# A change to a kernel

A Trainium2 kernel in Tile. Each change is traced through the code before it is run; then its result is given, and at the end why.

## The inputs

From the reference program:

~~~python
D_MODEL = 1024
BATCH = 1
SEQ = 1024
DEPTH = 1
ATT_GROUPS = ((128, 1), (512, 4), (2048, 16))
ATT_HEADS_PER_GROUP = 8
ATT_HEAD_DIM = 64
N_ATT_HEADS = len(ATT_GROUPS) * ATT_HEADS_PER_GROUP
ATT_QKV = N_ATT_HEADS * ATT_HEAD_DIM
ATT_WIDTH = ATT_HEADS_PER_GROUP * ATT_HEAD_DIM
ALIBI_MAX_EXP = 8.0
NEG_INF = -1e30
HGRN_EXPAND = 128
HGRN_HEADS = D_MODEL // HGRN_EXPAND
HGRN_KEY = HGRN_EXPAND
HGRN_VAL = D_MODEL // HGRN_HEADS
HGRN_FDIM = HGRN_HEADS * HGRN_KEY
HGRN_WIDTH = HGRN_HEADS * HGRN_VAL
HGRN_CHUNK = 64
D_FF = ((8 * D_MODEL + 3 * 256 - 1) // (3 * 256)) * 256
DEEPNORM_ALPHA = (2.0 * DEPTH) ** 0.25
DEEPNORM_BETA = (8.0 * DEPTH) ** -0.25
LN_EPS = 1e-5
RMS_EPS = 1e-6
IN_SPLITS = (ATT_QKV, ATT_QKV, ATT_QKV,
             HGRN_FDIM, HGRN_FDIM, HGRN_FDIM,
             HGRN_WIDTH, HGRN_WIDTH,
             D_MODEL, D_MODEL)
IN_COL_SCALE = (1.0, 1.0, DEEPNORM_BETA, 1.0, 1.0, 1.0, DEEPNORM_BETA, 1.0, 1.0, 1.0)
def setup_inputs(seed: int = 0) -> dict:
    key = jax.random.key(seed)
    ks = jax.random.split(key, 20)
    f32 = jnp.float32
    def nrm(k, shape, scale):
        return jax.random.normal(k, shape, f32) * scale
    x = nrm(ks[0], (BATCH, SEQ, D_MODEL), 1.0)
    ln_in_g = 1.0 + nrm(ks[1], (D_MODEL,), 0.02)
    ln_in_b = nrm(ks[2], (D_MODEL,), 0.02)
    piece_keys = jax.random.split(ks[3], len(IN_SPLITS))
    w_in = jnp.concatenate(
        [nrm(pk, (DEPTH, D_MODEL, c), (D_MODEL ** -0.5) * sc)
         for pk, c, sc in zip(piece_keys, IN_SPLITS, IN_COL_SCALE)], axis=-1)
    hgrn_lb = nrm(ks[4], (2, DEPTH + 1, HGRN_FDIM), 0.1)
    hgrn_norm_g = 1.0 + nrm(ks[5], (DEPTH, HGRN_VAL), 0.02)
    w_att_up = nrm(ks[6], (DEPTH, ATT_WIDTH, D_MODEL), ATT_WIDTH ** -0.5)
    w_hgrn_up = nrm(ks[7], (DEPTH, HGRN_WIDTH, D_MODEL), HGRN_WIDTH ** -0.5)
    w_o = nrm(ks[8], (DEPTH, D_MODEL, D_MODEL), (D_MODEL ** -0.5) * DEEPNORM_BETA)
    ln1_g = 1.0 + nrm(ks[9], (DEPTH, D_MODEL), 0.02)
    ln1_b = nrm(ks[10], (DEPTH, D_MODEL), 0.02)
    w_ffn_in = nrm(ks[11], (DEPTH, D_MODEL, 2 * D_FF), (D_MODEL ** -0.5) * DEEPNORM_BETA)
    w_ffn_out = nrm(ks[12], (DEPTH, D_FF, D_MODEL), (D_FF ** -0.5) * DEEPNORM_BETA)
    ln2_g = 1.0 + nrm(ks[13], (DEPTH, D_MODEL), 0.02)
    ln2_b = nrm(ks[14], (DEPTH, D_MODEL), 0.02)
    return {"x": x, "ln_in_g": ln_in_g, "ln_in_b": ln_in_b, "w_in": w_in,
            "hgrn_lb": hgrn_lb, "hgrn_norm_g": hgrn_norm_g,
            "w_att_up": w_att_up, "w_hgrn_up": w_hgrn_up, "w_o": w_o,
            "ln1_g": ln1_g, "ln1_b": ln1_b, "w_ffn_in": w_ffn_in, "w_ffn_out": w_ffn_out,
            "ln2_g": ln2_g, "ln2_b": ln2_b}
def setup_inputs(seed=0):
    import zlib
    import numpy as np
    out = dict(_drawn_inputs(seed))
    spreads = {}
    factors = {'hgrn_lb': 8.0,
     'hgrn_norm_g': 23.431,
     'ln1_g': 7.75,
     'ln1_b': 7.914,
     'ln2_g': 20.715,
     'ln2_b': 21.707,
     'w_att_up': 4.952}
    for name, (base, spread) in spreads.items():
        noise = np.random.default_rng([zlib.crc32(name.encode()), seed]).standard_normal(out[name].shape)
        drawn = base * np.exp(spread * noise) if base else spread * noise
        out[name] = __import__('jax').numpy.asarray(drawn.astype(out[name].dtype))
    for name, factor in factors.items():
        out[name] = (out[name] * factor).astype(out[name].dtype)
    return out
~~~

## The kernel

This version passes the check below. Parts that the changes do not touch are left out, as marked.

~~~python
import math
from contextlib import ExitStack
import numpy as np
import concourse.bass as bass
import concourse.tile as tile
from concourse import mybir
from concourse._compat import with_exitstack
F32 = mybir.dt.float32
F32R = mybir.dt.float32r
I32 = mybir.dt.int32
AF = mybir.ActivationFunctionType
OP = mybir.AluOpType
AX = mybir.AxisListType
PSUM = bass.MemoryType.PSUM
DRAM = bass.MemoryType.DRAM
D = 1024
T = 1024
KT = D // 128
HALF = 512
COLS = 11776
D_FF = 2816
NF = D_FF // 128
ALPHA = 2.0 ** 0.25
LN_EPS = 1e-5
RMS_EPS = 1e-6
NEG = -1e30
AQ, AK, AV = 0, 1536, 3072
HQ, HF, HB, HI, HG = 4608, 5632, 6656, 7680, 8704
GA, GH = 9728, 10752
QSCALE = 64 ** -0.5
CQ = 0.5 * 128 ** -0.5
SLOPES = [float(np.float32(2.0) ** np.float32(-8.0 * n / 24)) for n in range(1, 25)]
# ... lines 33 to 59 left out
        same = il[:, None] == (c // 64)[None]
# ... lines 61 to 65 left out
CST_PAD = 160
SMT_PAD = 832
TABW = 128 * 5 + 64 + 256 + 384 + 256 + 192
class Block:
    evac_ahead = 1000
    def __init__(self, ctx, tc, x, ln_in_g, ln_in_b, w_in, hgrn_lb, hgrn_norm_g, w_att_up, w_hgrn_up,
# ... lines 72 to 75 left out
        self.w_in, self.lbw, self.ng = w_in[0], hgrn_lb, hgrn_norm_g[0]
        self.wa, self.wr, self.wo = w_att_up[0], w_hgrn_up[0], w_o[0]
        self.wfi, self.wfo, self.tabs, self.out = w_ffn_in[0], w_ffn_out[0], tabs, out[0]
        self.dbg = dbg or {}
        nc = self.nc
        self.npj = 0
        self.issued = {}
        self.psum = ctx.enter_context(tc.tile_pool(name="psum", bufs=1, space=PSUM))
        self.cst = ctx.enter_context(tc.tile_pool(name="cst", bufs=1))
        self.tiny = ctx.enter_context(tc.tile_pool(name="tiny", bufs=1))
        self.pad(self.cst, CST_PAD)
        self.wpool = self.pool("wp", "right")
        self.wp = self.wpool.__enter__()
        dram = ctx.enter_context(tc.tile_pool(name="dram", bufs=1, space=DRAM))
        def scratch(name, n):
            if name in self.dbg:
                return [self.dbg[name][i] for i in range(n)]
            return [dram.tile([128, 1024], F32, name=f"{name}{i}") for i in range(n)]
# ... lines 94 to 99 left out
        self.hg_d = [{n: dram.tile([128, T], F32, name=f"hg{h}{n}") for n in ("t0", "t1", "q", "v", "g")}
                     for h in range(8)]
        self.at_d = [{(k, g): dram.tile([128, T], F32, name=f"at{j}{k}{g}") for k in "qkv" for g in range(3)}
                     for j in range(4)]
        self.td = [dram.tile([128, 4, HALF], F32, name=f"td{i}") for i in range(3)]
        self.gd = {p: dram.tile([128, NF // 2, HALF], F32, name=f"gd{p}") for p in range(1, 8)}
        self.consts()
    def pad(self, pool, n):
        if n:
            self.nc.gpsimd.memset(pool.tile([128, n // 4], F32, name=f"pad{n}"), 0.0)
    def ps_pj(self, i=None):
        if i is None:
            self.npj += 1
            i = self.npj
        return self.psum.tile([128, HALF], F32, tag=f"pj{i % 4}", name="pj", bufs=1)
    def ps_sd(self):
        return self.psum.tile([128, HALF], F32, tag="sd", name="sd", bufs=4)
    def consts(self):
        nc, cst = self.nc, self.cst
        tb = cst.tile([128, 384], F32, name="tabs_sb")
        nc.scalar.dma_start(tb[:, 0:128], self.tabs[:, 0:128])
        def rest():
            nc.scalar.dma_start(tb[:, 128:192], self.tabs[:, 640:704])
            nc.scalar.dma_start(tb[:, 192:384], self.tabs[:, 1600:TABW])
        self.rest = rest
        o = 0
        def take(n):
            nonlocal o
            v = tb[:, o:o + n]
            o += n
            return v
# ... lines 131 to 134 left out
        self.mhalf = cst.tile([128, 8], F32, name="mhalf")
        nc.vector.memset(self.mhalf, -0.5)
    def columns(self, pool):
        nc = self.nc
        rows = pool.tile([128, 128], F32, name="vrows")
        at, r = {}, 0
# ... lines 141 to 147 left out
        a, b = self.cst.tile([128, 32], F32, name="vc"), self.cst1.tile([128, 33], F32, name="vc1")
# ... lines 149 to 152 left out
    def vec_bcast(self, pool, src, name):
        t = pool.tile([128, D], F32, name=name)
        self.nc.scalar.dma_start(t, bass.AP(tensor=src.tensor, offset=src.offset, ap=[[0, 128], [1, D]]))
        return t
    def stats(self, pool, y, tag):
        nc = self.nc
        st = self.tiny.tile([128, 2, 6], F32, name=f"bn{tag}", tag="bnst", bufs=3)
        for j in range(2):
            nc.vector.bn_stats(st[:, j, :], y[:, HALF * j:HALF * (j + 1)])
        mv = self.tiny.tile([128, 4], F32, name=f"mv{tag}", tag="bnmv", bufs=3)
        self.rstd(mv, st)
        return mv
    def rstd(self, mv, st):
        nc = self.nc
        nc.vector.bn_aggr(mv[:, 0:2], st)
        nc.vector.tensor_scalar(mv[:, 2:3], mv[:, 1:2], LN_EPS, None, op0=OP.add)
        nc.gpsimd.tensor_tensor(mv[:, 2:3], mv[:, 2:3], self.mhalf[:, 0:1], OP.pow)
    def split(self, hi, lo, src, eng_hi="act", eng_lo="pool", key=None):
        nc = self.nc
        if eng_hi == "act":
            nc.scalar.copy(hi, src)
        else:
            nc.vector.tensor_copy(hi, src)
        e = nc.gpsimd if eng_lo == "pool" else nc.vector
        ins = e.tensor_sub(lo, src, hi.bitcast(F32))
        if key:
            self.ordered(key, ins)
    def ordered(self, key, ins):
        last = self.issued.get(key)
        if last is not None:
            self.tc.add_manual_dep(ins.ins, last, mybir.DependencyInfo(
                mybir.DependencyClass.NoSync, mybir.DependencyReason.DATA), reason=f"order of {key}")
        self.issued[key] = ins.ins.name
        return ins
    gone = None
    def left(self, ins):
        self.gone = ins.ins.name
    def behind(self, ins):
        if self.gone is not None:
            self.tc.add_manual_dep(ins.ins, self.gone, mybir.DependencyInfo(
                mybir.DependencyClass.NoSync, mybir.DependencyReason.DATA), reason="order behind an evacuation")
    def queued(self, dst, src):
        self.ordered("loads", self.nc.sync.dma_start(dst, src))
    def granules(self, pool=None, bufs=4):
        p = pool or self.wp
        return [p.tile([128, 4, 128], F32R, name=n, tag=n, bufs=bufs) for n in ("w_hi", "w_lo")]
    def weights(self, w, r0, nk, c0, pool=None, bufs=2):
        nc, wp = self.nc, pool or self.wp
        raw = self.wraw.tile([128, nk, 128], F32, name="w_raw", tag="wraw", bufs=bufs)
        nc.sync.dma_start(raw, w[r0:r0 + 128 * nk, c0:c0 + 128].rearrange("(k p) c -> p k c", p=128))
        out = []
        for k0 in range(0, nk, 4):
            hi, lo = self.granules(pool)
            self.split(hi, lo, raw[:, k0:k0 + 4, :])
            out += [(hi[:, k, :], lo[:, k, :]) for k in range(4)]
        return out
    def mm3(self, ps, whi, wlo, xhi, xlo, first, last, **kw):
        nc = self.nc
        nc.tensor.matmul(ps, whi, xhi, start=first, stop=False, **kw)
        nc.tensor.matmul(ps, whi, xlo, start=False, stop=False, **kw)
        nc.tensor.matmul(ps, wlo, xhi, start=False, stop=last, **kw)
    def project(self, w, nk, c0, xhi, xlo, evac):
        self.project_many([(w, nk, c0, evac, self.weights(w, 0, nk, c0))], xhi, xlo)
    def project_many(self, jobs, xhi, xlo):
        for h in range(2):
            s = slice(HALF * h, HALF * (h + 1))
            for _, nk, _, evac, ws in jobs:
                ps = self.ps_pj()
                for k, (hi, lo) in enumerate(ws):
                    self.mm3(ps, hi, lo, xhi[:, k, s], xlo[:, k, s], k == 0, k == nk - 1)
                with self.tc.high_priority(offset=self.evac_ahead):
                    evac(h, ps)
    def normalise(self, pool, y, x, mv):
        nc = self.nc
        nc.vector.scalar_tensor_tensor(mv[:, 3:4], mv[:, 0:1], -1.0, mv[:, 2:3], op0=OP.mult, op1=OP.mult)
        nc.scalar.activation(y, x, AF.Identity, bias=mv[:, 3:4], scale=mv[:, 2:3])
    def transposed(self, pool, n, q, g, b, v=None, bufs=2, on_act=(1, 3, 6)):
# ... lines 230 to 234 left out
        if v is None:
            v = pool.tile([128, 4, 128], F32, name="tsv", tag="tsv", bufs=bufs)
# ... lines 237 to 244 left out
    def phase0(self, pool):
        nc, kept, rest = self.nc, [], []
        def hold(n):
            t = pool.tile([128, D], F32, name=n, tag="xt", bufs=7)
            return t, [t[:, HALF * i:HALF * (i + 1)].rearrange("p (k c) -> p k c", k=4) for i in range(2)]
        xs = []
        def load():
            tt = len(xs)
            if tt < 8:
                xs.append(hold("xt"))
                for h in range(2 if tt == 0 else 1):
                    s = slice(HALF * h, HALF * (h + 1)) if tt == 0 else slice(0, D)
                    nc.sync.dma_start(xs[tt][0][:, s], self.x[128 * tt:128 * (tt + 1), s])
        for tt in range(8):
            for _ in range(4 if tt == 0 else 1):
# ... lines 260 to 270 left out
            def put(name, v, c=c):
                hi, lo = self.xb[name]
                self.split(hi[:, :, c], lo[:, :, c], v, eng_lo="dve")
            if tt < 4:
                v = [self.half3("v11"), self.half3("v21") if tt == 0 else
                     pool.tile([128, 4, 128], F32, name=f"v21{tt}")]
# ... lines 277 to 300 left out
    def residual(self, pool, vecs):
        nc = self.nc
        g, b = self.ln["in"]
        gb, bb = self.vec_bcast(vecs, g, "ginb"), self.vec_bcast(vecs, b, "binb")
        for tt in range(8):
            a = pool.tile([128, D], F32, name="a0", tag="st", bufs=4)
            nc.sync.dma_start(a, self.ah_d[tt])
            nc.vector.scalar_tensor_tensor(a, a, ALPHA, gb, op0=OP.mult, op1=OP.mult)
            nc.vector.scalar_tensor_tensor(a, bb, ALPHA, a, op0=OP.mult, op1=OP.add)
            nc.scalar.dma_start(self.ahs_d[tt], a)
            yield
    @staticmethod
    def order_src(ps, g, kind):
        if g == 0:
            return ps
        if g == 1 and kind != "q":
            return ps.rearrange("p (s r) -> p r s", r=4)
        return ps.rearrange("p (u i r) -> p r i u", i=4, r=4)
    @staticmethod
    def order_dst(t, g, kind):
        if g == 0:
            return t
        if g == 1 and kind != "q":
            return t.rearrange("p (r s) -> p r s", r=4)
        return t.rearrange("p (r i u) -> p r i u", r=4, i=4)
    def plain(self, dst, g=0, kind="v"):
        nc = self.nc
        def evac(l, ps, add):
            t = self.evh()
            o, s = self.order_dst(t, g, kind), self.order_src(ps, g, kind)
            if add is None:
                nc.scalar.copy(o, s)
            else:
                self.left(nc.vector.tensor_tensor(o, self.order_src(add, g, kind), s, OP.add))
            nc.sync.dma_start(dst[:, HALF * l:HALF * (l + 1)], t)
        return evac
    def tanhs(self, dst):
        nc = self.nc
        def evac(l, ps, add):
            t = self.evh()
            if add is not None:
                self.left(nc.vector.tensor_add(t, add, ps))
            nc.scalar.activation(t, ps if add is None else t, AF.Tanh, scale=0.5)
            nc.sync.dma_start(dst[:, HALF * l:HALF * (l + 1)], t)
        return evac
    def silu2(self, dst):
        nc = self.nc
        def evac(l, ps, add):
            t, x = self.evh(), ps
            if add is not None:
                x = add
                nc.vector.tensor_add(x, add, ps)
            nc.scalar.activation(t, x, AF.Tanh, scale=0.5)
            self.left(nc.vector.scalar_tensor_tensor(t, t, 1.0, x, op0=OP.add, op1=OP.mult))
            nc.sync.dma_start(dst[:, HALF * l:HALF * (l + 1)], t)
        return evac
# ... lines 357 to 374 left out
    ORDER = (1, 2, 6, 5, 7, 3, 4)
    def block(self, n, g, name):
        t = self.blk.tile([128, 4, 128], F32, name=f"w{name}", tag=f"{name}{g}", bufs=1)
        c, r = self.cols[4 * n + 2 * g + int(name[1]) - 1], HALF * (int(name[2]) - 1)
        self.nc.sync.dma_start(t, self.w_in[r:r + HALF, c:c + 128].rearrange("(k p) c -> p k c", p=128))
        return t
    def stream(self, tiles):
# ... lines 382 to 384 left out
        after = {6: "a11", 7: "a21", 3: "a12", 4: "a22"}
        A = [{b: self.block(0, g, b) for b in ("a11", "a12", "a21", "a22")} for g in range(2)]
        state = [{}, {}]
        ready = {}
        def early(n):
            return tc.high_priority(offset=self.evac_ahead if n else 0)
        def sums(i):
            if i >= len(seq):
                return
            n, g, p = seq[i]
            a = A[g]
            with early(n):
                if p == 6:
                    a["s1"] = self.blk.tile([128, 4, 128], F32, name="ws1", tag=f"s1{g}", bufs=1)
                    self.behind(nc.vector.tensor_add(a["s1"], a["a21"], a["a22"]))
                    nc.gpsimd.tensor_sub(a["a21"], a["a11"], a["a21"])
                    nc.vector.tensor_sub(a["a11"], a["s1"], a["a11"])
                    a["s3"], a["s2"] = a["a21"], a["a11"]
                elif p == 3:
                    self.behind(nc.vector.tensor_sub(a["a12"], a["a12"], a["s2"]))
                    a["s4"] = a["a12"]
        def prep(i):
            if i >= len(seq):
                return
            n, g, p = seq[i]
            with early(n):
                ready[i] = self.granules()
                self.split(*ready[i], A[g][self.PRODUCTS[p][0]])
            if p in after and 4 * n + 4 < len(tiles):
                A[g][after[p]] = self.block(n + 1, g, after[p])
        def bank(n, g, b):
            return self.ps_pj(2 * g + (n + b) % 2)
        def keep(ps, tag):
            t = self.ws.tile([128, HALF], F32, name="wkeep", tag=tag, bufs=1)
            nc.scalar.copy(t, ps)
            return t
# ... lines 421 to 455 left out
    def slot(self, n, name, shape=(T,), dt=F32):
        t = self.slp.tile([128, T], F32, name=name, tag=f"s{n}", bufs=1)[:, :int(np.prod(shape))]
        if len(shape) == 2:
            t = t.rearrange("p (a b) -> p a b", b=shape[1])
        elif len(shape) == 3:
            t = t.rearrange("p (a b c) -> p a b c", b=shape[1], c=shape[2])
        return t
    def half(self, name):
        return self.sm.tile([128, HALF], F32, name=name, tag="half", bufs=5)
    def evh(self):
        return self.evp.tile([128, HALF], F32, name="evh", tag="evh", bufs=3)
    def half3(self, name):
        return self.half(name).rearrange("p (k c) -> p k c", k=4)
    def fetch(self, n, name, src, halves=False):
        t = self.slot(n, name)
        if halves:
            for h in range(2):
                self.nc.sync.dma_start(t.rearrange("p (r h x) -> p h r x", r=4, h=2)[:, h],
                                       src[:, HALF * h:HALF * (h + 1)].rearrange("p (r x) -> p r x", r=4))
        else:
            self.nc.sync.dma_start(t, src)
        return t
    def turned(self, dst, cols):
        nc = self.nc
        for b in range(2):
            ps = self.ps_sd()
            for k in range(4):
                nc.tensor.transpose(ps[:, 128 * k:128 * (k + 1)], cols(4 * b + k), self.ident)
            nc.scalar.copy(dst[:, 4 * b:4 * b + 4, :], ps.rearrange("p (k d) -> p k d", k=4))
        return dst
    def att_small(self, n, w=8):
        return self.smt.tile([128, 2, w], F32, name=n, tag=n, bufs=1)
    def ttr(self, o, ps, bi, m):
        self.nc.vector.tensor_tensor_reduce(o, ps, bi, 1.0, -3e38, OP.add, OP.max, m)
    def att_bias(self, j, g):
        c0, c1 = ((0, 256), (256, 640), (640, 896))[g]
        n, two = c1 - c0, [self.half("bias") for _ in range(2 if g == 1 else 1)]
        out = [two[hd][:, 0:n] if g == 1 else two[0][:, n * hd:n * hd + n] for hd in range(2)]
        for hd, t in enumerate(out):
            self.nc.sync.dma_start(t, self.tabs[:, 704 + c0:704 + c1])
            self.nc.gpsimd.tensor_scalar(t, t, 8.0 * SLOPES[8 * g + 2 * j + hd], None, op0=OP.mult)
        return out
    def copied(self, i, o, s):
        if i % 2:
            self.nc.scalar.copy(o, s)
        else:
            self.nc.vector.tensor_copy(o, s)
    HD = (slice(0, 64), slice(64, 128))
    FAR = [(s, 128, s, 0) for s in (2, 3, 4, 5, 8)] + [(2, 640, 5, 640), (3, 640, 8, 640), (4, 640, 9, 0)]
    def att_pre(self, j):
        d = self.at_d[j]
        return self.fetch(0, "q1", d["q", 1], True), self.fetch(1, "k1", d["k", 1], True)
    def att_far(self, j, qk):
        nc, ident, HD, d = self.nc, self.ident, self.HD, self.at_d[j]
        M1, M2, M12, LB = (self.att_small(n) for n in ("M1", "M2", "M12", "LB"))
        NL = self.smt.tile([128, 2, 2, 8], F32, name="NL", tag="NL", bufs=1)
# ... lines 512 to 515 left out
        tiles = {n: self.slot(n, "pf") for n in (2, 3, 4, 5, 8)}
        tiles[9] = self.smt.tile([128, 256], F32, name="pf", tag="pf", bufs=1)
        nc.gpsimd.memset(LB, 0.0)
        def P1(r, hd):
            s, o = self.FAR[2 * r + hd][:2]
            return tiles[s][:, o:o + 384]
        def P2(r, hd):
            s1, _, s, o = self.FAR[2 * r + hd]
            if s1 != s:
                return tiles[s][:, o:o + 256].rearrange("p (e c) -> p e c", e=2)
            return tiles[s][:, 0:1024].rearrange("p (e c) -> p e c", e=2)[:, :, 0:128]
# ... lines 527 to 578 left out
        def turn1(r):
            for hd in range(2):
                ps, p = self.ps_sd(), P1(r, hd)
                for n in range(3):
                    nc.tensor.transpose(ps[:, 128 * n:128 * n + 128], p[:, 128 * n:128 * n + 128], ident)
                self.copied(hd, p, ps[:, 0:384])
        def turn2(r0):
            for hd in range(2):
                ps = self.ps_sd().rearrange("p (r e c) -> p r e c", r=2, e=2)
                for r in range(2):
                    for e in range(2):
                        nc.tensor.transpose(ps[:, r, e], P2(r0 + r, hd)[:, e], ident)
                for r in range(2):
                    self.copied(hd, P2(r0 + r, hd), ps[:, r])
# ... lines 593 to 604 left out
        O = [self.ps_sd(), self.ps_sd()]
# ... lines 606 to 622 left out
        OL = self.slot(7, "ol")
# ... lines 624 to 628 left out
    def to_rows0(self, perm, src):
# ... lines 630 to 636 left out
        for n, name in enumerate(("N12r", "L12r")):
            tmp = self.sm.tile([128, 2, 8, 8], F32, name="xtmp", tag="xtmp", bufs=1)
# ... lines 639 to 644 left out
    def near_pre(self, j):
        return (self.fetch(1, "q0", self.at_d[j]["q", 0]), self.fetch(2, "k0", self.at_d[j]["k", 0]),
                self.att_bias(j, 0))
    def att_near(self, j, pre):
# ... lines 649 to 654 left out
        P = []
        def rows(tt, hd):
            w = P[tt // 2][:, hd, tt % 2, :]
            if tt:
                return ((slice(0, 128), w),)
            return (slice(64, 128), w[64:128, 128:256]), (slice(0, 64), w[0:64, 0:128])
# ... lines 661 to 693 left out
        V = self.turned(v.rearrange("p (k d) -> p k d", k=8), lambda kt: v[:, 128 * kt:128 * kt + 128])
# ... lines 695 to 704 left out
        RB = self.slot(1, "rb", (8, 2, 64))
# ... lines 706 to 712 left out
        def tile(tt, hd):
            return P[tt // 2][:, hd, tt % 2, :]
# ... lines 715 to 724 left out
        RL = [self.ps_sd(), self.ps_sd()]
# ... lines 726 to 728 left out
        O = [self.ps_sd(), self.ps_sd()]
# ... lines 730 to 749 left out
    def hgrn_setup(self):
        nc, cst = self.nc, self.cst1
        l = self.lbraw.rearrange("p (a b c) -> p a b c", a=2, b=2)
        m = cst.tile([128, 2, 8], F32, name="lbm")
# ... lines 754 to 760 left out
        self.ga = cst.tile([128, 2, 8], F32, name="ga")
        self.gb = cst.tile([128, 2, 8], F32, name="gb")
        self.gna = cst.tile([128, 2, 8], F32, name="gna")
# ... lines 764 to 766 left out
        self.ngc = cst.tile([128, 1], F32, name="ngc")
        nc.vector.tensor_scalar(self.ngc, self.ngraw, 0.5, None, op0=OP.mult)
        self.d1 = {}
        for n in (64, 66):
            d = cst.tile([128, 8, n], F32, name=f"d1{n}")
# ... lines 772 to 774 left out
        self.amx = cst.tile([128, 4, 128], F32, name="amx")
        self.amy = cst.tile([128, 4, 64], F32, name="amy")
        nc.gpsimd.memset(self.amx, 0.0)
        nc.gpsimd.memset(self.amy, 0.0)
    def hgrn_pre(self, h):
        return {n: self.fetch(s, n, self.hg_d[h][n]) for s, n in ((1, "t0"), (0, "q"), (3, "t1"))}
    def hgrn_dir(self, h, d, st):
# ... lines 782 to 785 left out
        A = st["fa"][:, HALF * d:HALF * d + HALF].rearrange("p (c i) -> p c i", i=64)
        B = self.slot(7 + d, "fb", (8, 66))
# ... lines 788 to 798 left out
        def scan(f, n, rev):
            f = f.rearrange("p c i -> p (c i)")
            f = f[:, ::-1] if rev else f
            nc.vector.tensor_tensor_scan(f, f, self.d1[n], 0.0, op0=OP.mult, op1=OP.add)
# ... lines 803 to 806 left out
        R = B[:, :, 1:65]
# ... lines 808 to 818 left out
        dec = st["dec", d] = self.smt.tile([128, 2, 8], F32, name="dec", tag="dec", bufs=4)
        nc.gpsimd.tensor_copy(dec[:, 0, :], A[:, :, 63 if d == 0 else 0])
        nc.gpsimd.tensor_copy(dec[:, 1, :], B[:, :, 0 if d == 0 else 65])
    def hgrn_keys(self, st, d):
        nc, out = self.nc, []
        for b in (0, 1) if d == 0 else (1, 0):
            pt, kT = self.ps_sd(), self.half3("hkT")
            for k in range(4):
                nc.tensor.transpose(pt[:, 128 * k:128 * (k + 1)], st["ki", d][:, 4 * b + k, :], self.ident)
            nc.scalar.copy(kT, pt.rearrange("p (k c) -> p k c", k=4))
            out.append(kT)
        return out
    def hgrn_states(self, st, d, kT, vT):
        nc, dec = self.nc, st["dec", d]
        S = self.slot(6 + d, "hS", (8, 128))
        cs = list(range(8)) if d == 0 else list(range(7, -1, -1))
        E = None
        for b in range(2):
# ... lines 837 to 841 left out
            for jj, c in enumerate(part):
# ... lines 843 to 846 left out
                En = self.sm.tile([128, 128], F32, name="hR", tag="hR", bufs=3)
# ... lines 848 to 852 left out
                E = En
        return S
    def hgrn_scores(self, st, b):
        nc = self.nc
        px = self.ps_sd().rearrange("p (k c) -> p k c", k=4)
        py = self.ps_sd()[:, :256].rearrange("p (k c) -> p k c", k=4)
        N_, F_ = slice(0, 64), slice(64, 128)
# ... lines 860 to 875 left out
    def hgrn_out(self, st, b, am, vT, S):
# ... lines 877 to 887 left out
        ss = self.smt.tile([128, 4], F32, name="hss", tag="hss", bufs=2)
        sq, on = self.half3("hsq"), self.half3("hon")
# ... lines 890 to 895 left out
    def hgrn_side(self, h, st):
# ... lines 897 to 909 left out
        S = {0: self.hgrn_states(st, 0, k0, vT)}
# ... lines 911 to 916 left out
        on = [self.hgrn_out(st, b, am[b], vT, S) for b in range(2)]
# ... lines 918 to 925 left out
    def pool(self, name, side="left"):
        return self.tc.tile_pool(name=name, bufs=1, side=side, reuse_waits="tile")
    def load_split(self, pool, src, hi, lo):
        raw = pool.tile([128, T], F32, name="st_raw", tag="st", bufs=4)
        self.nc.sync.dma_start(raw, src)
        self.split(hi, lo, raw)
    def phase1(self):
        tiles, units = self.tiles()
        blkpool, wspool, xpool = (self.pool(n, "right") for n in ("blk", "ws1", "xT"))
        self.blk, self.ws, xp = (z.__enter__() for z in (blkpool, wspool, xpool))
        self.xb = {n: [xp.tile([128, 4, HALF], F32R, name=f"x{n}{z}") for z in ("hi", "lo")]
# ... lines 937 to 954 left out
        for k in work:
            there = k or there
            if now:
                wait -= 1
                if wait <= 0:
                    w = next(now, None)
                    if w is None:
                        now = None
                    free = free or w is None or w < 0
                    wait = abs(w or 0)
            if units and there >= units[0][0]:
                n, i, fetch, rest = units[0]
                if free and pre is None:
                    pre = fetch(i)
                if now is None:
                    now, wait, free = rest(i, pre), 1, False
                    pre, units = None, units[1:]
            elif not units and not now:
                if late < 0:
                    pass
                elif late == 0:
# ... lines 976 to 978 left out
                    self.ah, self.al = (ap.tile([128, 4, T], F32R, name=z) for z in ("att_hi", "att_lo"))
                    rs = self.residual(self.sp, self.evp)
                elif late % 3 == 2:
                    next(rs, None)
                elif late % 6 == 4 and late <= 22:
                    i = late // 6
                    self.load_split(self.sp, self.att_d[i], self.ah[:, i, :], self.al[:, i, :])
                late += 1
        assert late > 23, late
        for z in (resp, xpool, wspool, blkpool):
            z.__exit__(None, None, None)
    def wo_chunk(self, hl, c):
        nc, wp = self.nc, self.wp
        hi, lo = hl
        raw = self.wraw.tile([128, KT, 128], F32, name="w_raw", tag="wraw", bufs=2)
        nc.sync.dma_start(raw, self.wo[:, 128 * c:128 * c + 128].rearrange("(k p) c -> p k c", p=128))
        s = slice(128 * (c % 4), 128 * (c % 4) + 128)
        self.split(hi[:, :, s], lo[:, :, s], raw)
    def phase2(self):
        nc = self.nc
        gc, bc = self.col["g1"], self.col["b1"]
        with ExitStack() as es:
# ... lines 1001 to 1008 left out
            self.rh, self.rl = (rp.tile([128, KT, T], F32R, name=n) for n in ("rec_hi", "rec_lo"))
            mp = es.enter_context(self.pool("mp", "right"))
            m0 = [self.rawp.tile([128, 2, HALF], F32, name=f"mT0{k}", tag="fraw", bufs=4) for k in range(4)]
            m1 = mp.tile([128, KT, HALF], F32, name="mT1")
            def mrow(k, h):
                return m1[:, k, :] if h else m0[k // 2][:, k % 2, :]
            sp = self.sp
            def tgate(i):
                t = sp.tile([128, T], F32, name="tg", tag="st", bufs=4)
                nc.sync.dma_start(t, self.tg_d[i])
                return t
            for d in range(8):
                t = tgate(d)
                def evac(h, ps, d=d, t=t):
                    s = slice(HALF * h, HALF * (h + 1))
                    nc.vector.scalar_tensor_tensor(mrow(d, h), t[:, s], 1.0, ps, op0=OP.add, op1=OP.mult)
                self.load_split(sp, self.rec_d[d], self.rh[:, d, :], self.rl[:, d, :])
                self.project(self.wa, 4, 128 * d, self.ah, self.al, evac)
            wo = [[mp.tile([128, KT, HALF], F32R, name=f"wo0{n}") for n in ("hi", "lo")]]
            for d in range(8):
                t = tgate(8 + d)
                def evac(h, ps, d=d, t=t):
                    s = slice(HALF * h, HALF * (h + 1))
                    nc.vector.scalar_tensor_tensor(t[:, s], t[:, s], 1.0, ps, op0=OP.add, op1=OP.mult)
                    nc.vector.tensor_add(mrow(d, h), mrow(d, h), t[:, s])
                self.project(self.wr, KT, 128 * d, self.rh, self.rl, evac)
                if d % 2:
                    self.wo_chunk(wo[0], d // 2)
            for z in (self.recp, self.stp, self.attp):
                z.__exit__(None, None, None)
            self.h1p = self.pool("h1p")
            hp = self.h1p.__enter__()
            self.xb = {n: [hp.tile([128, 4, HALF], F32R, name=f"x{n}{z}") for z in ("hi", "lo")]
                       for n in ("t1", "b11", "b21", "t2")}
            wop = es.enter_context(self.pool("wop"))
            wo.append([wop.tile([128, KT, HALF], F32R, name=f"wo1{n}") for n in ("hi", "lo")])
            for c in range(4, 8):
                self.wo_chunk(wo[1], c)
            yp = es.enter_context(self.pool("yp"))
            raws = []
            def rest(t, y):
                with self.tc.high_priority(offset=2 * self.evac_ahead if t == 7 else 0):
                    mv = self.stats(yp, y, "1")
                    if t == 7:
                        nc.vector.tensor_scalar(y, y, mv[:, 0:1], mv[:, 2:3], op0=OP.subtract, op1=OP.mult)
                    else:
                        self.normalise(yp, y, y, mv)
                    on = (0, 1, 3, 4, 6, 7) if 4 <= t < 7 else (1, 3, 4, 6)
                    self.h1_blocks(yp, t, lambda q, v=None: self.transposed(yp, y, q, gc, bc, v, on_act=on),
                                   last=t >= 3)
                nc.scalar.dma_start(self.n1_d[t], y)
            for t in range(8):
                ms = []
                for k0 in (0, 4):
                    mh, ml = self.granules()
                    tk = slice(128 * (t % 4), 128 * (t % 4) + 128)
                    if t < 4:
                        for k in (0, 2):
                            self.split(mh[:, k:k + 2, :], ml[:, k:k + 2, :], m0[(k0 + k) // 2][:, :, tk],
                                       eng_lo="dve" if t == 0 and k0 else "pool")
                    else:
                        self.split(mh, ml, m1[:, k0:k0 + 4, tk])
                    ms += [(mh[:, k, :], ml[:, k, :]) for k in range(4)]
                y = yp.tile([128, D], F32, name="y1", tag="y1", bufs=2)
                nc.sync.dma_start(y, self.ahs_d[t])
                def half(hh, y=y, ms=ms, t=t):
                    ps = self.ps_pj()
                    for k, (mh, ml) in enumerate(ms):
                        whi, wlo = (z[:, k, :] for z in wo[hh])
                        self.mm3(ps, mh, ml, whi, wlo, k == 0, k == KT - 1)
                    s = slice(HALF * hh, HALF * (hh + 1))
                    with self.tc.high_priority(offset=self.evac_ahead if t == 7 else 0):
                        nc.vector.scalar_tensor_tensor(y[:, s], ps, 0.5, y[:, s], op0=OP.mult, op1=OP.add)
# ... lines 1082 to 1089 left out
                if t in (5, 6):
                    raws.append(self.ffn_raws(t - 5))
                if t == 6:
                    raws.append(self.ffn_raws(2, self.wraw, "wraw", 2))
                if t == 7:
                    self.first_groups = [self.wino_project(raws[f], lambda *a, f=f: self.first_evac[f](*a), 1 + f)
# ... lines 1096 to 1099 left out
    PRODUCTS = {5: ("s1", "t1"), 1: ("a11", "b11"), 2: ("a12", "b21"), 6: ("s2", "t2"), 3: ("s4", "b22"),
                7: ("s3", "t3"), 4: ("a22", "t4")}
    def h1_blocks(self, pool, t, v, last=False):
        nc = self.nc
        c = slice(128 * (t % 4), 128 * (t % 4) + 128)
        def put(name, v):
            hi, lo = self.xb[name]
            self.split(hi[:, :, c], lo[:, :, c], v,
                       eng_lo="dve" if last else "pool")
        if t < 4:
            for i, n in enumerate(("b11", "b21")):
                put(n, v(i))
            return
        def later(i, name, v):
            nc.sync.dma_start(self.td[i][:, :, c], v)
        def tmp():
            return pool.tile([128, 4, 128], F32, name="tsum", tag="tsum", bufs=3)
        def less(o, a, i, name):
            hi, lo = (z[:, :, c].bitcast(F32) for z in self.xb[name])
            nc.vector.tensor_sub(o, a, hi)
            nc.vector.tensor_sub(o, o, lo)
# ... lines 1121 to 1127 left out
        t3 = tmp()
        (nc.vector if last else nc.gpsimd).tensor_sub(t3, b22, b12)
        later(1, "t3", t3)
        later(0, "b22", b22)
        t4 = tmp()
        hi, lo = (z[:, :, c].bitcast(F32) for z in self.xb["b21"])
# ... lines 1134 to 1136 left out
    def wino_a(self, A, name):
        nc = self.nc
        how = {"s1": ("a21", "a22", OP.add, nc.vector), "s2": ("s1", "a11", OP.subtract, nc.vector),
               "s3": ("a11", "a21", OP.subtract, nc.gpsimd), "s4": ("a12", "s2", OP.subtract, nc.vector)}
        if name not in A:
            a, b, op, e = how[name]
            A[name] = o = A["sum"]()
            e.tensor_tensor(o, A[a], A[b], op)
        return A[name]
    def wino_project(self, raws, evac, ahead=0):
        nc = self.nc
        A = {"sum": lambda: self.ws.tile([128, 4, 128], F32, name="wsum", tag="wsum", bufs=3)}
        for i, r in enumerate(raws):
            for j in range(2):
                A[f"a{i + 1}{j + 1}"] = r[:, 4 * j:4 * j + 4, :]
        banks = {}
        def product(n, bank, first):
            a, b = self.PRODUCTS[n]
            hi, lo = self.granules()
            self.split(hi, lo, self.wino_a(A, a))
            xhi, xlo = self.xb[b]
            if first:
                banks[bank] = self.ps_pj() if ahead > 1 and bank != 2 or not ahead and bank == 2 else self.ps_sd()
            ps = banks[bank]
            for k in range(4):
                self.mm3(ps, hi[:, k, :], lo[:, k, :], xhi[:, k, :], xlo[:, k, :], first and k == 0, k == 3,
                         skip_group_check=True)
            return ps
        def keep(ps, pool=None, tag="wkeep", bufs=3):
            with self.tc.high_priority(offset=self.evac_ahead):
                t = (pool or self.ws).tile([128, HALF], F32, name="wkeep", tag=tag, bufs=bufs)
                nc.scalar.copy(t, ps)
            return t
        def out(i, l, ps, add):
            with self.tc.high_priority(offset=self.evac_ahead):
                evac(i, l, ps, add)
        if not ahead:
            m5 = keep(product(5, 2, True))
            yield
        m1 = keep(product(1, 1, True))
        c11 = product(2, 3, True)
        if ahead:
            yield
        out(0, 0, c11, m1)
        if ahead:
            m5 = keep(product(5, 2, True))
            u2 = keep(product(6, 1, False), *((self.fp, "fu", 2) if ahead < 3 else ()))
            yield
        else:
            u2 = keep(product(6, 1, False))
        out(0, 1, product(3, 2, False), u2)
        out(1, 1, product(7, 1, False), m5)
        yield
        out(1, 0, product(4, 1, False), None)
    def ffn_raws(self, f, pool=None, tag="fraw", bufs=4):
        out = []
        for c in (128 * f, D_FF + 128 * f):
            r = (pool or self.rawp).tile([128, KT, 128], F32, name="f_raw", tag=tag, bufs=bufs)
            self.nc.sync.dma_start(r, self.wfi[:, c:c + 128].rearrange("(k p) c -> p k c", p=128))
            out.append(r)
        return out
    def ffn_in(self):
        nc = self.nc
        with ExitStack() as es:
            hb = es.enter_context(self.pool("h1b"))
            for n in ("b22", "t3", "t4"):
                self.xb[n] = [hb.tile([128, 4, HALF], F32R, name=f"x{n}{z}") for z in ("hi", "lo")]
# ... lines 1204 to 1207 left out
            def evac_of(f):
                c = acts[f] = fp.tile([128, T], F32, name="fc", tag="fc", bufs=4)
                th = fp.tile([128, T], F32, name="fth", tag="fth", bufs=2)
                def evac(i, l, ps, add):
                    s = slice(HALF * l, HALF * (l + 1))
                    if i == 0:
                        nc.vector.tensor_add(c[:, s], add, ps)
                        nc.scalar.activation(th[:, s], c[:, s], AF.Tanh, scale=0.5)
                        nc.vector.scalar_tensor_tensor(th[:, s], th[:, s], 1.0, c[:, s], op0=OP.add, op1=OP.mult)
                        return
                    u = ps
                    if add is not None:
                        u = add
                        nc.vector.tensor_add(u, u, ps)
                    nc.vector.scalar_tensor_tensor(c[:, s], th[:, s], 0.5, u, op0=OP.mult, op1=OP.mult)
                    if l == 0 or f % 2:
                        nc.sync.dma_start(self.gd[4 if l else 1 + f % 2][:, f // 2], c[:, s])
                return evac
            def sums(f):
                a11, a21, a12, a22 = (acts[f - 1 + i][:, HALF * l:HALF * (l + 1)] for i in range(2) for l in range(2))
                t = fp.tile([128, T], F32, name="fs", tag="fgl", bufs=2)
                s4 = fp.tile([128, T], F32, name="fs4", tag="fgh", bufs=2)[:, 0:HALF]
                s1, s2 = (t[:, HALF * i:HALF * (i + 1)] for i in range(2))
                nc.vector.tensor_add(s1, a21, a22)
                nc.vector.tensor_sub(a21, a11, a21)
                nc.vector.tensor_sub(s2, s1, a11)
                nc.vector.tensor_sub(s4, a12, s2)
                for p, z in ((5, s1), (6, s2), (7, a21), (3, s4)):
                    nc.sync.dma_start(self.gd[p][:, f // 2], z)
            def vecs(v):
                t = self.abp.tile([128, D], F32, name="ab", tag="ab", bufs=2)
                nc.scalar.dma_start(t, bass.AP(tensor=v.tensor, offset=v.offset, ap=[[0, 128], [1, D]]))
                ab.append(t)
            self.first_evac = [evac_of(f) for f in range(3)]
            for i, n in enumerate(("b22", "t3", "t4")):
                for k in (0, 2):
                    tag = "fgh" if k else "fgl"
                    r = fp.tile([128, 2, HALF], F32, name="t_raw", tag=tag, bufs=2)
                    nc.sync.dma_start(r, self.td[i][:, k:k + 2, :])
                    hi, lo = self.xb[n]
                    self.split(hi[:, k:k + 2, :], lo[:, k:k + 2, :], r, eng_lo="dve")
            ab = []
            held, *rest, grp = self.first_groups
# ... lines 1251 to 1253 left out
            for f in range(2, NF):
                if f > 2:
                    grp = self.wino_project(nxt, evac_of(f))
                next(grp)
                if f + 1 < NF:
                    nxt = self.ffn_raws(f + 1)
                next(held, None)
                if f % 2 == 0:
                    sums(f - 1)
# ... lines 1263 to 1267 left out
                if 5 <= f < 21 and f % 2:
                    t = f // 2 - 2
                    n = fp.tile([128, D], F32, name="res", tag="fc", bufs=4)
                    nc.sync.dma_start(n, self.n1_d[t])
                    nc.vector.scalar_tensor_tensor(n, n, ALPHA, ab[0], op0=OP.mult, op1=OP.mult)
                    nc.vector.scalar_tensor_tensor(n, ab[1], ALPHA, n, op0=OP.mult, op1=OP.add)
                    nc.scalar.dma_start(self.ahs_d[t], n)
            self.first_rows = []
            for f in range(6):
                p, tag, n = (self.rawp, "fraw", 4) if f < 4 else (self.abp, "ab", 2)
                r = p.tile([128, D], F32, name="w_rows", tag=tag, bufs=n)
                nc.sync.dma_start(r, self.wfo[256 * f:256 * f + 128, :])
                self.first_rows.append(r)
            next(held, None)
            sums(NF - 1)
        self.h1p.__exit__(None, None, None)
    def ffn_out(self):
        nc, NP = self.nc, NF // 2
        with ExitStack() as es:
            fob = es.enter_context(self.pool("fob"))
            def place(z, f, dt=F32):
                return fob.tile([128, HALF], dt, name=f"w{z}_{f}", tag=f"w{z}_{f}", bufs=1)
            EARLY = len(self.first_rows)
            W = {(z, f): place(z, f) for z in ("11", "21", "12", "22") for f in range(NP) if z[0] == "2" or f >= EARLY}
            for f, t in enumerate(self.first_rows):
                W["11", f], W["12", f] = t[:, 0:HALF], t[:, HALF:D]
            Y = [fob.tile([128, D], F32, name=f"y{t}") for t in range(8)]
            bn = [fob.tile([128, 2, 6], F32, name=f"st{t}") for t in range(8)]
            g2, b2 = (fob.tile([128, D], F32, name=n) for n in ("g2", "b2"))
            def load(z, f):
                i, k = int(z[0]) - 1, int(z[1]) - 1
                r = 128 * (2 * f + i)
                self.queued(W[z, f], self.wfo[r:r + 128, HALF * k:HALF * (k + 1)])
# ... lines 1301 to 1305 left out
            pairs = [(p, f, n % 3) for n, (p, f) in enumerate(z for z in seq if z[1] % 2 == 0)]
            loaded, raws, ready, last, t2s = 0, {}, {}, {}, {}
            order = [("t1", f) for f in range(EARLY)] + [("t2", f) for f in range(EARLY)]
            order += [("t1", f) for f in range(EARLY, NP)] + [("t2", f) for f in range(EARLY, NP)]
            order += [(z, f) for z in ("t4", "t3", "last") for f in range(NP)]
            todo = {}
            for n, z in enumerate(order):
                todo.setdefault(n + NP - EARLY if z[0] != "last" or z[1] < EARLY else 5 * NP + z[1], []).append(z)
            def acts(p, f):
                while len(raws) < 3 and pairs:
                    q, k, m = pairs.pop(0)
                    n = min(2, NP - k)
                    raws[q, k] = (self.wraw, self.wraw, self.abp)[m].tile(
                        [128, 2, HALF], F32, name="a_raw", tag="wraw", bufs=(2, 2, 1)[m])
                    self.queued(raws[q, k][:, :n], self.gd[q][:, k:k + n])
                r = raws[p, f - f % 2]
                if f % 2 or f + 1 == NP:
                    del raws[p, f - f % 2]
                return pair(r[:, f % 2])
            def pair(src):
                n = src.shape[1]
                hi, lo = (self.ws.tile([128, HALF], F32R, name=f"g{tag}", tag=tag, bufs=3)[:, :n]
                          for tag in ("wsum", "wkeep"))
                self.split(hi, lo, src, eng_lo="dve", key="sums")
                return hi, lo
            def weights(src):
                hi, lo = (z.rearrange("p k c -> p (k c)") for z in self.granules())
                self.split(hi, lo, src, eng_lo="dve", key="sums")
                return hi, lo
            def extra(z, f):
                b = {k: W.get((k, f)) for k in ("11", "12", "21", "22")}
                if z == "last":
                    last[f] = place("11", f, F32R), place("12", f, F32R)
                    self.split(*last[f], b["21"], eng_lo="dve", key="sums")
                    return
                if z == "t2":
                    t2s[f] = fob.tile([128, HALF], F32, name="t2", tag="t2", bufs=NP)
                out, x, y = {"t1": (b["11"], b["12"], b["11"]), "t2": (t2s.get(f), b["22"], b["11"]),
                             "t4": (b["21"], b["21"], t2s.get(f)), "t3": (b["12"], b["22"], b["12"])}[z]
                self.ordered("sums", nc.vector.tensor_sub(out, x, y))
# ... lines 1346 to 1360 left out
            def out(p, g):
                i, k = where[p]
                y = Y[g + 4 * i][:, HALF * k:HALF * (k + 1)]
                with self.tc.high_priority(offset=self.evac_ahead):
                    nc.vector.tensor_add(y, y, banks[g][p in (2, 5, 3)])
                if p in (2, 3, 7, 4):
                    nc.vector.bn_stats(bn[g + 4 * i][:, k, :], y)
            def finish(t):
                y, halves = Y[t], t > 5
                mv = self.tiny.tile([128, 4], F32, name="mv2", tag="bnmv", bufs=3)
                self.rstd(mv, bn[t])
                if halves:
                    for n in range(2):
                        for k in range(2):
# ... lines 1375 to 1378 left out
                            else:
                                nc.vector.scalar_tensor_tensor(y[:, s], y[:, s], mv[:, 2:3], b2[:, s],
                                                               op0=OP.mult, op1=OP.add)
                                nc.sync.dma_start(self.out[128 * t:128 * (t + 1), s], y[:, s])
                else:
                    self.normalise(fob, y, y, mv)
                    nc.gpsimd.tensor_mul(y, y, g2)
                    nc.vector.tensor_add(y, y, b2)
            stores = []
            def end(t, now):
                finish(t)
                if t < 6:
                    stores.append((now + 3, t))
            def store(now):
                while stores and stores[0][0] <= now:
                    t = stores.pop(0)[1]
                    nc.sync.dma_start(self.out[128 * t:128 * (t + 1), :], Y[t])
            AHEAD = 3
# ... lines 1397 to 1420 left out
            def load4(c):
                if c < len(chunks):
                    (g, f), n = chunks[c], min(4, NP - chunks[c][1])
                    pool, bufs = ((self.wraw, 2), (self.wraw, 2), (self.abp, 1))[c % 3]
                    halves[c] = pool.tile([128, 4, 128], F32, name="a_raw", tag="wraw", bufs=bufs)[:, :n]
                    self.queued(halves[c], self.gd[4][:, f:f + n, 128 * g:128 * (g + 1)])
            def split4(c):
                if c < len(chunks):
                    acts4[c] = pair(halves[c].rearrange("p k c -> p (k c)"))
# ... lines 1430 to 1451 left out
    def phase3(self):
        self.ffn_in()
        self.ffn_out()
    def run(self):
        self.phase1()
        self.phase2()
        self.phase3()
@with_exitstack
def block_kernel(ctx, tc, *args):
    Block(ctx, tc, *args).run()
_INS = ["x", "ln_in_g", "ln_in_b", "w_in", "hgrn_lb", "hgrn_norm_g", "w_att_up", "w_hgrn_up", "w_o",
        "ln1_g", "ln1_b", "w_ffn_in", "w_ffn_out", "ln2_g", "ln2_b"]
def kernel(**inputs):
# ... lines 1465 to 1468 left out
    for name in _INS + ["tabs"]:
        a = make_tables() if name == "tabs" else np.ascontiguousarray(inputs[name])
        arrays[f"in_{name}_dram"] = a
        args.append(nc.dram_tensor(f"in_{name}_dram", a.shape, mybir.dt.from_np(a.dtype), kind="ExternalInput").ap())
    args.append(nc.dram_tensor("out_0_dram", (1, T, D), F32, kind="ExternalOutput").ap())
# ... lines 1474 to 1478 left out
~~~

## The check

Each version is built for the chip and then run in the instruction-level simulator with its race detector on. The run must end, and the outputs must be finite and agree with the reference within bounds. A version can fail by a data race, a semaphore race, a deadlock, NaN or inf, wrong values, a read of memory that it has not written, or a refusal by the build. The simulator fills memory that was never written with NaN and refuses most reads of bytes that still belong to an earlier tile. Tile gives a tile its slot at its first write; tiles of one tag take their slots in the order in which the code first writes them, while other ready work may be reordered; a deadlock over slots is found when the kernel is built.

## Change 1, to the kernel above

~~~diff
--- before.py
+++ after.py
@@ -187,9 +187,10 @@
     gone = None
     def left(self, ins):
         self.gone = ins.ins.name
-    def behind(self, ins):
-        if self.gone is not None:
-            self.tc.add_manual_dep(ins.ins, self.gone, mybir.DependencyInfo(
+    def behind(self, ins, last=None):
+        last = last or self.gone
+        if last is not None:
+            self.tc.add_manual_dep(ins.ins, last, mybir.DependencyInfo(
                 mybir.DependencyClass.NoSync, mybir.DependencyReason.DATA), reason="order behind an evacuation")
     def queued(self, dst, src):
         self.ordered("loads", self.nc.sync.dma_start(dst, src))
@@ -987,13 +988,13 @@
         assert late > 23, late
         for z in (resp, xpool, wspool, blkpool):
             z.__exit__(None, None, None)
-    def wo_chunk(self, hl, c):
+    def wo_chunk(self, hl, c, by="pool"):
         nc, wp = self.nc, self.wp
         hi, lo = hl
         raw = self.wraw.tile([128, KT, 128], F32, name="w_raw", tag="wraw", bufs=2)
         nc.sync.dma_start(raw, self.wo[:, 128 * c:128 * c + 128].rearrange("(k p) c -> p k c", p=128))
         s = slice(128 * (c % 4), 128 * (c % 4) + 128)
-        self.split(hi[:, :, s], lo[:, :, s], raw)
+        self.split(hi[:, :, s], lo[:, :, s], raw, eng_lo=by)
     def phase2(self):
         nc = self.nc
         gc, bc = self.col["g1"], self.col["b1"]
@@ -1043,7 +1044,7 @@
             wop = es.enter_context(self.pool("wop"))
             wo.append([wop.tile([128, KT, HALF], F32R, name=f"wo1{n}") for n in ("hi", "lo")])
             for c in range(4, 8):
-                self.wo_chunk(wo[1], c)
+                self.wo_chunk(wo[1], c, "dve")
             yp = es.enter_context(self.pool("yp"))
             raws = []
             def rest(t, y):
@@ -1188,11 +1189,13 @@
         out(1, 1, product(7, 1, False), m5)
         yield
         out(1, 0, product(4, 1, False), None)
-    def ffn_raws(self, f, pool=None, tag="fraw", bufs=4):
+    def ffn_raws(self, f, pool=None, tag="fraw", bufs=4, after=None):
         out = []
         for c in (128 * f, D_FF + 128 * f):
             r = (pool or self.rawp).tile([128, KT, 128], F32, name="f_raw", tag=tag, bufs=bufs)
-            self.nc.sync.dma_start(r, self.wfi[:, c:c + 128].rearrange("(k p) c -> p k c", p=128))
+            ins = self.nc.sync.dma_start(r, self.wfi[:, c:c + 128].rearrange("(k p) c -> p k c", p=128))
+            if after:
+                self.behind(ins, after)
             out.append(r)
         return out
     def ffn_in(self):
@@ -1243,7 +1246,9 @@
                 for k in (0, 2):
                     tag = "fgh" if k else "fgl"
                     r = fp.tile([128, 2, HALF], F32, name="t_raw", tag=tag, bufs=2)
-                    nc.sync.dma_start(r, self.td[i][:, k:k + 2, :])
+                    ins = nc.sync.dma_start(r, self.td[i][:, k:k + 2, :])
+                    if i == 0:
+                        b22_load = ins.ins.name
                     hi, lo = self.xb[n]
                     self.split(hi[:, k:k + 2, :], lo[:, k:k + 2, :], r, eng_lo="dve")
             ab = []
@@ -1256,7 +1261,7 @@
                     grp = self.wino_project(nxt, evac_of(f))
                 next(grp)
                 if f + 1 < NF:
-                    nxt = self.ffn_raws(f + 1)
+                    nxt = self.ffn_raws(f + 1, after=b22_load if f == 2 else None)
                 next(held, None)
                 if f % 2 == 0:
                     sums(f - 1)
~~~

### Trace

**Step 1. The hunks, in order.**
- `behind(self, ins, last=None)`: the target of the manual edge becomes `last or self.gone`. No buffer is touched.
- `wo_chunk(self, hl, c, by="pool")`: passes `eng_lo=by` to `split`. It touches `raw` (tag `wraw`, 2 slots) and a [128, 8, 128] slice of `hi` and `lo`.
- Chunks 4 to 7 call it with `"dve"`. It touches `wo1hi` and `wo1lo` in pool `wop`.
- `ffn_raws(..., after=None)`: keeps the DMA's handle and, with `after`, calls `behind`. It touches tag `fraw`, or `wraw` when a pool is passed.
- The `t_raw` loop stores the name of the load for `i == 0`. It touches tags `fgl` and `fgh`, 2 slots each.
- In the loop over `f`, `ffn_raws(f + 1, after=b22_load if f == 2 else None)`. It touches only the two raw tiles of f = 3.

**Step 2. Old callers of `behind`.** `sums` in `stream` calls `self.behind(nc.vector.tensor_add(...))` and `self.behind(nc.vector.tensor_sub(...))` with no second argument. Then `last or self.gone` is `self.gone`, which is None at first and afterwards a non-empty name. With None the test `if last is not None` skips the edge, as before. With a name the same edge is recorded. Those edges are unchanged.

**Step 3. Chunks 0 to 3 of `wo`.** `self.wo_chunk(wo[0], d // 2)` at d = 1, 3, 5, 7 takes `by="pool"`, which equals the default of `split`. Nothing moves there.

**Step 4. Chunks 4 to 7, legality.** `split` takes `e = nc.gpsimd if eng_lo == "pool" else nc.vector`, so "dve" selects Vector. The instruction is `tensor_sub(lo, src, hi.bitcast(F32))`. `src` is `raw`, [128, 8, 128] F32. `hi[:, :, s]` is [128, 8, 128] out of [128, 8, 512], with s = 0:128 for c = 4 and 384:512 for c = 7. `lo` has the same shape in F32R. All three are in SBUF and all start at partition 0. The Trainium skill's page on VectorE gives a hang only where two SBUF inputs start in different quadrants; both here start in quadrant 0. Output in F32R from Vector also occurs in `h1_blocks` with `eng_lo="dve"`, with the same kind of strided slice. The operands are legal in this form.

**Step 5. Chunks 4 to 7, data order.** `hi` comes from `nc.scalar.copy(hi, src)`, and the Vector subtract reads it across engines. Does some wait depend on the subtract having been on Pool? The wait comes from the tracked accesses of `hi`, `raw` and `lo`, not from an engine name. For c = 4 and 5, `raw` takes the two `wraw` slots; c = 6 needs the release of c = 4's tile, whose last reader is now the Vector subtract instead of the Pool one. The release depends on all accessors, so the DMA of c = 6 waits on that subtract. The readers of `wo1lo`, the matmuls in `half(1)`, likewise follow a tracked write. The subtraction computes in fp32 on Vector, and `src - hi` is the same quantity on either engine.

**Step 6. Could Vector block on itself?** Pool `wop` opens after `recp`, `stp` and `attp` close, under `reuse_waits="tile"`. If it lies on bytes of `rec_hi` or of a `tg` tile, the subtract waits for matmuls and for evacuations such as `nc.vector.scalar_tensor_tensor(t[:, s], ...)`. Could such an evacuation stand behind the subtract on the Vector queue and need it? All those evacuations come earlier in the code, and none reads `wo[1]`. The subtract has a dependency on whatever tile it overwrites, so it is issued after that tile's accessors. The later `y` evacuations need `wo[1]` through matmuls, and the subtract needs none of them. Each arrow goes from earlier code to later code, so no cycle exists. No tile has been added either, so space is as before.

**Step 7. The handle in `ffn_raws`.** `ins = self.nc.sync.dma_start(...)`, and `behind` reads `ins.ins`. `queued` passes the return of the same call to `ordered`, which reads `ins.ins` and `ins.ins.name`. The attribute exists for a DMA. Calls without `after` (`ffn_raws(t - 5)`, `ffn_raws(2, self.wraw, "wraw", 2)`, and f + 1 from 4 to 21) skip `behind`, so the stale `self.gone` of phase 1 is not picked up.

**Step 8. The name `b22_load`.** i = 0, k = 0 stores the name of the load into `fgl`; i = 0, k = 2 replaces it with that of the load into `fgh`. For i = 1 and 2 it stays. The loop always runs before `for f in range(2, NF)`, so the local is bound when f = 2. For f = 3 and later, the conditional gives None. For f = 2, `f + 1 < NF` is 3 < 22, so exactly two DMAs receive an edge, each to the k = 2 load.

**Step 9. Does the edge close a cycle?** The k = 2 load needs its `fgh` slot and `td[0]`. It is the first printed `fgh` tile; `sums` uses that tag only from `sums(1)` on, later in the loop. `td[0]` is written by `later(0, "b22", b22)` for t = 4 to 7, from earlier code. Neither uses the f = 3 raws. On the other side, `fraw` has 4 slots: f = 0 and f = 1 take two each, while f = 2 sits in `wraw`. The f = 3 tiles need two released. Lines 1251-1253, which advance `held` and `rest`, are left out; the advance itself is unaltered. Could the b22 load wait for readers of those raws? Its sources are the stores and whatever earlier tile held its bytes, all written before the f = 3 loads in code. The edge points from an older load to a younger one, and the younger takes its slot only at its own write. It can hold nothing the older needs. No cycle follows.

**Step 10. Does the NoSync edge remove protection?** The skill's DMA page says two DMAs through one engine complete in no guaranteed order. Does anything need completion here? The f = 3 load writes a `fraw` tile from `self.wfi`; the b22 load writes `t_raw` from `td[0]`. They share no live bytes, so issue order alone suffices. The RAW wait for `split` on `r`, and the slot wait on `fraw`, are separate tracked edges. Both instructions are on `nc.sync`, so an order without a semaphore is meaningful.

**Step 11. Weighing.** No shape, value, PSUM bank or tile count changes. The riskiest new access is the Vector write of `wo1lo` over bytes of the closed pools; `reuse_waits="tile"`, with tracked accesses, orders it. The riskiest new edge is the f = 3 load behind the b22 load, closed by the code order of step 9. What remains is unseen placement of pools and a changed schedule. The forecast is that the version passes.

Verdict before the run: it passes the check (chance of passing: 90 in 100).

### Result

The version passed the check. It also gave the right result on a Trainium2 chip.

## Why change 1 passed

A near version deadlocked:

~~~text
DeadlockException: Deadlock detected!
Tile w_rows_17095 (needed by I-17096, InstDMACopy from kernel.py::1286) is waiting for a slot of tag 'ab' of pool 'abp' (bufs=2); all of that tag's slots are held by ab_14338, ab_14340.
Tile wkeep_13908 (needed by I-13909, InstTensorCopy from kernel.py::1171) is waiting for a slot of tag 'wkeep' (without tag= or offset=, a tile's tag is its name) of pool 'ws' (bufs=3); all of that tag's slots are held by wkeep_13701, wkeep_13737, wkeep_13773.
[cut]
~~~

From that version to this one (the hunks that bear on the fault; one other is left out):

~~~diff
--- before.py
+++ after.py
@@ -81,5 +81,4 @@
         self.npj = 0
         self.issued = {}
-        self.last_td = []
         self.psum = ctx.enter_context(tc.tile_pool(name="psum", bufs=1, space=PSUM))
         self.cst = ctx.enter_context(tc.tile_pool(name="cst", bufs=1))
@@ -189,7 +188,8 @@
     def left(self, ins):
         self.gone = ins.ins.name
-    def behind(self, ins):
-        if self.gone is not None:
-            self.tc.add_manual_dep(ins.ins, self.gone, mybir.DependencyInfo(
+    def behind(self, ins, last=None):
+        last = last or self.gone
+        if last is not None:
+            self.tc.add_manual_dep(ins.ins, last, mybir.DependencyInfo(
                 mybir.DependencyClass.NoSync, mybir.DependencyReason.DATA), reason="order behind an evacuation")
     def queued(self, dst, src):
@@ -1113,7 +1113,5 @@
             return
         def later(i, name, v):
-            ins = nc.sync.dma_start(self.td[i][:, :, c], v)
-            if t == 7 and i:
-                self.last_td.append(ins)
+            nc.sync.dma_start(self.td[i][:, :, c], v)
         def tmp():
             return pool.tile([128, 4, 128], F32, name="tsum", tag="tsum", bufs=3)
@@ -1192,9 +1190,11 @@
         yield
         out(1, 0, product(4, 1, False), None)
-    def ffn_raws(self, f, pool=None, tag="fraw", bufs=4):
+    def ffn_raws(self, f, pool=None, tag="fraw", bufs=4, after=None):
         out = []
         for c in (128 * f, D_FF + 128 * f):
             r = (pool or self.rawp).tile([128, KT, 128], F32, name="f_raw", tag=tag, bufs=bufs)
-            self.nc.sync.dma_start(r, self.wfi[:, c:c + 128].rearrange("(k p) c -> p k c", p=128))
+            ins = self.nc.sync.dma_start(r, self.wfi[:, c:c + 128].rearrange("(k p) c -> p k c", p=128))
+            if after:
+                self.behind(ins, after)
             out.append(r)
         return out
@@ -1249,7 +1249,5 @@
                     ins = nc.sync.dma_start(r, self.td[i][:, k:k + 2, :])
                     if i == 0:
-                        for z in self.last_td:
-                            self.tc.add_manual_dep(z.ins, ins.ins.name, mybir.DependencyInfo(
-                                mybir.DependencyClass.NoSync, mybir.DependencyReason.DATA), reason="order of stores")
+                        b22_load = ins.ins.name
                     hi, lo = self.xb[n]
                     self.split(hi[:, k:k + 2, :], lo[:, k:k + 2, :], r, eng_lo="dve")
@@ -1264,5 +1262,5 @@
                 next(grp)
                 if f + 1 < NF:
-                    nxt = self.ffn_raws(f + 1)
+                    nxt = self.ffn_raws(f + 1, after=b22_load if f == 2 else None)
                 next(held, None)
                 if f % 2 == 0:
~~~

The place that could most easily break is a manual edge on the sync queue around the b22 loads. `self.behind(ins, after)` holds the two f = 3 raw loads behind the load named by `b22_load`, which is older in the code. That load waits for `td[0]` and for its slot or bytes, which come from older work, so the edge points the safe way.

The near version pointed backwards. `self.last_td.append(ins)` kept the t = 7 stores with nonzero `i`, and `self.tc.add_manual_dep(z.ins, ins.ins.name, ...)` held each behind b22 loads written later in the code. Such a store must read its `tsum` tile before that tile is released. A b22 load that needs this release, directly for its bytes or through the t = 7 work, can never be issued. Which link closes the ring is likely the tile release, but the placement of `fp` is left out.

The message names `w_rows_17095` waiting on `ab` and `wkeep_13908` waiting on `wkeep`. Both are later work queued up behind the block, likely consequences, and the list is cut. The rule is from the code: in `ordered`, the first argument waits for the second. A manual edge must therefore not make older work wait for younger work that needs it.

The trace in hindsight. The forecast was right. Step 9 decided it: the older b22 load needs nothing from the younger f = 3 tiles, and "The edge points from an older load to a younger one" states the direction that separates the two versions. Recounted: NF = 22; two f = 3 loads get an edge, both to the k = 2 load; `fraw` has 4 slots, two each for f = 0 and f = 1. Step 9 rested partly on the left-out lines that advance `held` and `rest`, and step 6 on unseen pool placement. The build and the simulator pass settle both doubts for the checker, and the chip gave the right result.

To carry over. When a change adds a manual order edge between DMAs, establish from the argument order which one waits, then check that the one waited for needs no slot, bytes or data that the waiting one must release.
